# A change to a kernel

A Trainium2 kernel in raw Bass. Each change is traced through the code before it is run; then its result is given, and at the end why.

## The inputs

From the reference program:

~~~python
D_MODEL = 1024
BATCH = 1
SEQ = 256
DEPTH = 2
GRID_W = 64
CTX_LEN = 256
N_MOD = 9
D_FF = 2816
EPS = 1e-6
ROPE_BASE = 10000.0
RET_WIDTH = D_MODEL // 2
RET_HEADS = 4
RET_HEAD_DIM = RET_WIDTH // RET_HEADS
RET_CHUNK = 128
S5_WIDTH = D_MODEL - RET_WIDTH
S5_GROUP = 16
S5_GROUPS = S5_WIDTH // S5_GROUP
S5_STATE = 64
S5_DT_MIN = 0.001
S5_DT_MAX = 0.1
AB_IN_WIDTH = 4 * RET_WIDTH + S5_WIDTH
NA_HEADS = 16
NA_HEAD_DIM = D_MODEL // NA_HEADS
NA_KH_MAX = 8
NA_KW = 16
NA_QBLOCK_W = 16
NA_KSPAN_W = 2 * NA_KW
NEG_INF = -1e30
kernel_name = "hybrid_retention_s5_natten_macaron_dit"
~~~

The reference program's inputs, by name, type and shape:

~~~text
x: float32 [1, 256, 1024]
c: float32 [1, 1024]
ctx: float32 [1, 256, 1024]
c_ctx: float32 [1024]
w_mod: float32 [2, 1024, 9216]
b_mod: float32 [2, 9216]
norm_g: float32 [2, 3, 1024]
ffn_w1: float32 [2, 2, 1024, 5632]
ffn_w2: float32 [2, 2, 2816, 1024]
w_in_ab: float32 [1, 1024, 2560]
w_out_ab: float32 [1, 1024, 1024]
ret_decay_logit: float32 [1, 2, 4]
s5_lam_re: float32 [1, 2, 32, 64]
s5_lam_im: float32 [1, 2, 32, 64]
s5_log_dt: float32 [1, 2, 32]
s5_b_re: float32 [1, 2, 32, 64, 16]
s5_b_im: float32 [1, 2, 32, 64, 16]
s5_c_re: float32 [1, 2, 32, 16, 64]
s5_c_im: float32 [1, 2, 32, 16, 64]
s5_d: float32 [1, 512]
s5_glu_w: float32 [1, 512, 512]
s5_glu_b: float32 [1, 512]
na_w_qkv: float32 [1, 1024, 3072]
na_w_o: float32 [1, 1024, 1024]
na_rpb: float32 [1, 16, 15, 31]
final_g: float32 [1024]
~~~

## The kernel

This version passes the check below. Parts that the changes do not touch are left out, as marked.

~~~python
from contextlib import ExitStack
import numpy as np
import concourse.bass as bass
from concourse import mybir
F32 = mybir.dt.float32
F32R = mybir.dt.float32r
ALU = mybir.AluOpType
ACT = mybir.ActivationFunctionType
AX = mybir.AxisListType
P = 128
D = 1024
KT = D // P
# ... lines 13 to 27 left out
SEGMENTS = (
    [(f"ffn0.{s}", n) for s, n in (("up0", 12), ("down0", 8), ("up1", 10), ("down1", 8))]
    + [("s5_in", 2), ("ret_in", 8), ("glu", 2), ("ab_out", 4)]
# ... lines 31 to 35 left out
BASE, SIZE, ORDER = {}, {}, []
_n = 0
for _name, _count in SEGMENTS:
    BASE[_name], SIZE[_name] = _n, _count
# ... lines 40 to 62 left out
C_IDENT, C_SWAP, C_COS, C_SIN, C_STEP, C_WINDOW = 0, 128, 256, 512, 768, 896
C_END = 960
def shape_constants():
    c = np.zeros((P, C_END), np.float32)
    c[:, C_IDENT:C_IDENT + P] = np.eye(P)
# ... lines 68 to 91 left out
def weight_tiles(x):
# ... lines 93 to 104 left out
    put("ret_in", w_in[:8])
    put("glu", column_tiles(x["s5_glu_w"][0], 256))
# ... lines 107 to 112 left out
def laid_out(x):
# ... lines 114 to 129 left out
    skip = np.zeros((32, 16, 32), np.float32)
    skip[np.arange(32), :, np.arange(32)] = x["s5_d"][0].reshape(16, 32).T
    out["s5_skip"] = skip.reshape(32, 512)
    b = np.stack([x["s5_b_re"][0], x["s5_b_im"][0]]).reshape(2, 2, 16, 2, 64, 16)
    out["s5_b"] = b.transpose(3, 4, 0, 2, 1, 5).reshape(P, 1024)
    c = np.stack([x["s5_c_re"][0], x["s5_c_im"][0]]).reshape(2, 2, 16, 2, 16, 64)
    out["s5_c"] = c.transpose(3, 5, 0, 2, 1, 4).reshape(P, 1024)
    out["decay"] = np.repeat(x["ret_decay_logit"][0].reshape(1, 8), P, 0)
    p, hd, r, c = np.ogrid[0:P, 0:NH, 0:6, 0:GRID_W]
    at = hd * RELH * RELW + (5 - p // GRID_W + r) * RELW - 48 + p % GRID_W + c
    rpb = x["na_rpb"].reshape(-1)
    out["na_bias"] = rpb[np.clip(at, 0, rpb.size - 1)].reshape(P, NH * 6 * GRID_W)
    return {n: np.ascontiguousarray(a) for n, a in out.items()}
def program(nc, i, out):
    with ExitStack() as ctx:
        def sem(name):
            return ctx.enter_context(nc.semaphore(name))
        def sbuf(name, shape, dt=F32, scope=ctx):
            return scope.enter_context(nc.sbuf_tensor(name, shape, dt))
        const = sbuf("const", [P, C_END])
        ones = sbuf("ones", [P, P])
        eps = sbuf("eps", [P, 1])
        mean_c = sbuf("mean_c", [P, 1])
        warm = sbuf("warm", [P, 1])
        std = sbuf("std", [P, 4])
        total = sbuf("total", [P, 4])
        rstd = sbuf("rstd", [P, 4])
        h = sbuf("h", [P, KT, T])
        a_hi = sbuf("a_hi", [P, KT, T], F32R)
        a_lo = sbuf("a_lo", [P, KT, T], F32R)
        w_raw = sbuf("w_raw", [P, 2, 2048])
        w_hi = sbuf("w_hi", [P, 2, 2048], F32R)
        w_lo = sbuf("w_lo", [P, 2, 2048], F32R)
        columns = sbuf("columns", [P, COLUMNS])
        bias_mod, gains, glu_b = columns[:, C_BIAS:C_GAIN], columns[:, C_GAIN:C_GLU], columns[:, C_GLU:C_COND]
        cond = sbuf("cond", [P, 2, D])
        half_pi = sbuf("half_pi", [P, 1])
        magic = sbuf("magic", [P, 1])
        cond_k = sbuf("cond_k", [P, KT, 2])
        modv = sbuf("modv", [P, 2 * CHUNKS, 2])
        mod_acc = sbuf("mod_acc", [P, 2, 2, 2])
        gain = sbuf("gain", [P, 2, KT])
        sq = sbuf("sq", [P, 2, T])
        sq_acc = sbuf("sq_acc", [P, T])
# ... lines 174 to 181 left out
        ps_sum = bank[3]
# ... lines 183 to 197 left out
        with ExitStack() as even:
# ... lines 199 to 202 left out
            with ExitStack() as s5:
                tcos = sbuf("tcos", [P, 2, 4, P], F32, s5)
                tsin = sbuf("tsin", [P, 2, 4, P], F32, s5)
                wb = sbuf("wb", [P, 4, 2, 4, 32], F32, s5)
                kt = sbuf("kt", [P, 2, 2, P], F32, s5)
# ... lines 208 to 214 left out
                cp = sbuf("cp", [P, 2, 2, 2, 10, 32], F32, s5)
                skip = sbuf("skip", [32, 16, 32], F32, s5)
# ... lines 217 to 246 left out
        hi_ready, lo_ready = sem("hi_ready"), sem("lo_ready")
        pe_done = sem("pe_done")
        ps_free = [sem("ps_free0"), sem("ps_free1")]
        mod_in = [sem("mod_in0"), sem("mod_in1")]
        h_in = [sem(f"h_in{n}") for n in range(KT // 2)]
        start_in = [sem(f"start_in{n}") for n in range(KT)]
        start_even, start_hi, start_lo = sem("start_even"), sem("start_hi"), sem("start_lo")
        start_product, start_copied, start_turned = sem("start_product"), sem("start_copied"), sem("start_turned")
        start_gain = sem("start_gain")
        mod_summed, mod_ready = sem("mod_summed"), sem("mod_ready")
        sil_ready, g_split = sem("sil_ready"), sem("g_split")
        sq_ready, sq_summed = sem("sq_ready"), sem("sq_summed")
        total_ready, std_ready = sem("total_ready"), sem("std_ready")
        rstd_ready, rstd_spread = sem("rstd_ready"), sem("rstd_spread")
        scaled_ready, a_hi_ready = sem("scaled_ready"), sem("a_hi_ready")
        a_ready, gain_ready = sem("a_ready"), sem("gain_ready")
        g_hi_ready, normed_lat = sem("g_hi_ready"), sem("normed_lat")
        dve_chain = sem("dve_chain")
        final_ready = sem("final_ready")
        s5_sem = {n: sem("s5_" + n) for n in (
            "rows", "loads", "skip", "act", "tanh", "sin", "b", "pads", "us_act", "wprod", "w", "cprod", "c", "present",
            "ang", "magic", "frac", "abs", "tables", "turned", "vt", "v", "kmm", "k", "rot", "z", "rates", "scan",
            "back", "x", "y", "gelu")}
        ret_sem = {n: sem("ret_" + n) for n in (
            "loads", "gam_in", "qk", "swapped", "rope", "gam", "exp1", "slope", "least", "cross", "exp2", "mask", "s", "p", "o",
            "osq", "kept", "gated", "sum", "std", "rstd", "spread", "mixed", "cast", "mix", "y_split", "ymix")}
        na_sem = {n: sem("na_" + n) for n in (
            "bias", "masked", "s", "added", "max", "exp", "recip", "scaled", "turned", "copied", "o",
            "hi", "mix")}
        out_stored = sem("out_stored")
        NORM_OF = (0, 2, 3, 5)
        FFN_T0 = (0, 0, 0, NCTX)
        NORM_T0 = (0, 0, 0, 0, 0, NCTX, NCTX)
        AFTER_NORM = ("ffn0.up0", "s5_in", "ffn1.up0", "ffn2.up0", "na_k", "ffn3.up0")
        def width(segment):
            if "down" in segment:
                return BLOCKS[int(segment[-1])] * P
            return 4 * 256 if segment == "glu" else 2048
        def g_base(segment):
            return 22 * int(segment[3]) + (BLOCKS[0] if segment.endswith("1") else 0)
        def segment_of(n):
            for s in ORDER:
                if BASE[s] <= n < BASE[s] + SIZE[s]:
                    return s
# ... lines 291 to 302 left out
        back = normed[:].rearrange("p n (d r j) -> p n d r j", d=2, r=2)
# ... lines 304 to 329 left out
        def c_products(engine, b, to, x):
            qd = slice(4 * b, 4 * b + 4)
            for n, (p, z) in enumerate(x):
                c = c_in[:, p, qd, :].rearrange("p c (a k) -> p c a k", a=1).broadcast_to([P, 4, 4, 16])
                l = pows[:, z, qd, :].rearrange("p c (n a) -> p c n a", a=1).broadcast_to([P, 4, 4, 16])
                ins = engine.tensor_tensor(to[n].rearrange("p (c n k) -> p c n k", c=4, n=4), c, l, ALU.mult)
            return ins
        def c_combine(engine, b, ri, of, op):
            for g in range(2):
                at = slice(64 * g, 64 * g + 64)
                ins = engine.tensor_tensor(cp[at, b % 2, :, ri, 1:9, 16 * g:16 * g + 16],
# ... lines 341 to 343 left out
        def table(x, pair):
            b, ql = pair // 2, pair % 2
            return x[:, b % 2, 2 * ql:2 * ql + 2, :].rearrange("p d (a j) -> p d a j", a=1).broadcast_to([P, 2, 2, P])
        def mixer_loads(sp, segment):
# ... lines 348 to 350 left out
            if segment == "ret_in":
# ... lines 352 to 354 left out
                sp.dma_start(skip[:].rearrange("p q c -> p (q c)"), i["s5_skip"]).then_inc(s5_sem["skip"], 16)
# ... lines 356 to 364 left out
        def _(sp):
# ... lines 366 to 373 left out
            def fetch_weights(n, size, slot):
                if not early(n, 2):
                    sp.wait_ge(lo_ready, n - 1)
                src = i["tiles"][bass.ds(n, 1), :, 0:size].rearrange("a p c -> (a p) c")
                sp.dma_start(w_raw[:, slot, 0:size], src).then_inc(w_in[slot], 16)
            def body(segment, it, last):
                for slot in range(2):
# ... lines 381 to 383 left out
                    elif not (last and slot):
                        fetch_weights(n + 1, width(segment), 1 - slot)
                    elif segment_of(BASE[segment] + SIZE[segment]):
                        fetch_weights(n + 1, width(segment_of(BASE[segment] + SIZE[segment])), 0)
# ... lines 388 to 395 left out
            sp.dma_start(const[:, C_IDENT:C_IDENT + P], i["const"][:, C_IDENT:C_IDENT + P]).then_inc(ident_in, 16)
# ... lines 397 to 403 left out
            sp.dma_start(const[:, P:C_END], i["const"][:, P:C_END]).then_inc(const_in, 16)
# ... lines 405 to 425 left out
        def _(act):
            def split_hi(n, size, slot):
# ... lines 428 to 430 left out
                nc.scalar.activation(w_hi[:, slot, 0:size], w_raw[:, slot, 0:size], ACT.Copy).then_inc(hi_ready, 1)
            def up(segment):
                t0 = FFN_T0[int(segment[3])]
                opens = segment in AFTER_NORM
                def finish(it, slot):
# ... lines 436 to 439 left out
                    nc.scalar.activation(g, gated[:, slot, t0:T], ACT.Copy).then_inc(g_hi_ready, 1)
                def body(it, last):
                    for slot in range(2):
                        nxt = width(segment) if not (last and slot) else width(segment_of(BASE[segment] + SIZE[segment]))
                        split_hi(BASE[segment] + 2 * it + slot + 1, nxt, 1 - slot)
                        finish(it, slot)
                if opens:
                    split_hi(BASE[segment] + 2, width(segment), 0)
# ... lines 448 to 466 left out
            def down(segment):
# ... lines 468 to 470 left out
                def step(t, slot, first=False):
                    if segment == "ab_out" and t == 0:
                        pass
                    elif not (isinstance(t, int) and t == tiles - 1):
                        split_hi(BASE[segment] + t + 1, width(segment), 1 - slot)
                    elif nxt:
                        split_hi(BASE[segment] + t + 1, width(nxt), 0)
# ... lines 478 to 520 left out
            def begin():
                def start_rows(m):
# ... lines 523 to 525 left out
                    nc.scalar.activation(start_row[:, m % 2, :], bank[m % 2][:, 0:2 * P], ACT.Copy).then_inc(start_copied, 1)
# ... lines 527 to 540 left out
                nc.scalar.activation(w_hi[:, 0, 0:512], w_raw[:, 0, 0:512], ACT.Copy).then_inc(start_hi, 1)
                nc.scalar.activation(w_hi[:, 0, 512:2048], w_raw[:, 0, 512:2048], ACT.Copy).then_inc(hi_ready, 1)
# ... lines 543 to 571 left out
            def mixer0():
                S, R = s5_sem, ret_sem
                base = BASE["ret_in"]
                norm(1)
                for j in range(2):
# ... lines 577 to 579 left out
                    for q in range(0, 2):
                        for s in range(4):
                            ins = nc.scalar.activation(
                                us[32 * s:32 * s + 32, 8 * j + q:8 * j + q + 5:4, :],
                                ps[j][32 * q:32 * q + 32, :, s::4], ACT.Copy)
                    ins.then_inc(S["us_act"], 1)
                def evacuate(j):
                    n = base + j
                    act.wait_ge(pe_done, n + 1)
                    p = ps[j % 2]
                    if j < 4:
                        nc.scalar.activation(qk[:, 2 * j:2 * j + 2, :], p[:, :, :], ACT.Copy).then_inc(R["qk"], 1)
                    elif j < 6:
                        nc.scalar.activation(vtok[:, :, (j - 4) * 256:(j - 3) * 256],
                                             p.rearrange("p a (b c) -> p (a b) c", b=2), ACT.Copy).then_inc(ps_free[j % 2], 1)
                    else:
                        nc.scalar.activation(gs[:, 2 * j - 12:2 * j - 10, :], p[:, :, :], ACT.Silu).then_inc(ps_free[j % 2], 1)
                def angles(b):
                    if b >= 2:
                        act.wait_ge(S["x"], 2 * b - 2)
                    for c in range(4):
                        ins = nc.scalar.activation(tsin[:, b % 2, c, :], const[:, C_STEP:C_STEP + P],
                                                   ACT.Copy, scale=turns[:, 4 * b + c:4 * b + c + 1])
# ... lines 603 to 605 left out
                def present_outputs(b):
# ... lines 607 to 609 left out
                    for ri in range(2):
                        for g in range(2):
                            at = slice(64 * g, 64 * g + 64)
                            ins = nc.scalar.activation(cp[at, b % 2, :, ri, 0::9, 16 * g:16 * g + 16],
                                                       c_in[at, ri, 4 * b:4 * b + 4, :].rearrange("p (q d) k -> p q d k", d=2),
                                                       ACT.Copy, scale=1.0 if ri == 0 else -1.0)
                    ins.then_inc(S["present"], 1)
                def scan_rates(pair):
                    if pair >= 2:
                        act.wait_ge(S["scan"], pair - 1)
                    for d in range(2):
                        ins = nc.scalar.activation(rates[:, pair % 2, d, :, 1:P],
                                                   ones[:, 1:P].rearrange("p (a j) -> p a j", a=1).broadcast_to([P, 2, P - 1]), ACT.Copy,
                                                   scale=r4[:, 2 * pair + d:2 * pair + d + 1])
                    ins.then_inc(S["rates"], 1)
                def sines(b):
                    act.wait_ge(S["frac"], b + 1)
                    nc.scalar.activation(tcos[:, b % 2], tsin[:, b % 2], ACT.Abs).then_inc(S["abs"], 1)
                    act.wait_ge(S["abs"], b + 1)
                    nc.scalar.activation(tsin[:, b % 2], tsin[:, b % 2], ACT.Sin, scale=-TWO_PI)
                    nc.scalar.activation(tcos[:, b % 2], tcos[:, b % 2], ACT.Sin, bias=half_pi[:, 0:1],
                                         scale=-TWO_PI).then_inc(S["tables"], 1)
                def turned(pair):
                    act.wait_ge(S["turned"], pair + 1)
                    nc.scalar.activation(vt[:, pair % 2].rearrange("p a b -> p (a b)"), bank[1 + pair % 2][:],
                                         ACT.Copy).then_inc(S["vt"], 1)
                def kernel_rows(pair):
                    b, ql = pair // 2, pair % 2
                    act.wait_ge(S["kmm"], 2 * b + 2)
# ... lines 639 to 646 stand in the diff
                    act.wait_ge(S["y"], pair + 1)
                    for t in range(4):
                        ins = nc.scalar.activation(y[32 * q:32 * q + 32, m, t::4],
                                                   bank[0][32 * t:32 * t + 32, q * P:(q + 1) * P], ACT.Gelu_apprx_tanh)
                    ins.then_inc(S["gelu"], 1)
                angles(0)
                present_outputs(0)
                scan_rates(0)
                scan_rates(1)
                split_hi(base + 1, 2048, 1)
                sines(0)
                evacuate(0)
                turned(0)
                turned(1)
                def slopes(hd):
                    act.wait_ge(R["loads"], 16)
                    act.wait_ge(R["gam"], 2)
                    act.wait_ge(S["v" if hd == 0 else "y"], 16)
                    nc.scalar.activation(decay_of[hd][:, 0, :], lag[:], ACT.Copy, scale=lg[4][:, 4 + hd:5 + hd]).then_inc(R["slope"], 1)
# ... lines 666 to 671 left out
                def keep(hd):
                    act.wait_ge(R["o"], hd + 1)
                    nc.scalar.activation(hsq[hd], ps_sum[:], ACT.Square).then_inc(R["osq"], 1)
                    nc.scalar.activation(heads[:, hd, :], ps_sum[:], ACT.Copy).then_inc(R["kept"], 1)
                def sigmoids(j):
                    act.wait_ge(pe_done, BASE["glu"] + j + 1)
# ... lines 678 to 681 left out
                for b in range(8):
                    if b:
                        gelu(2 * b - 1)
                    kernel_rows(2 * b)
                    kernel_rows(2 * b + 1)
                    split_hi(base + b + 2, 2048 if b < 6 else width("glu"), b % 2)
# ... lines 688 to 697 left out
                    gelu(2 * b)
# ... lines 699 to 708 left out
                gelu(15)
# ... lines 710 to 723 left out
                for hd in range(4):
                    act.wait_ge(R["mixed"], hd + 1)
                    nc.scalar.activation(a_hi[:, 4 + hd, :], heads[:, hd, :], ACT.Copy).then_inc(R["cast"], 1)
                down("ab_out")
            def mixer1():
                N = na_sem
                norm(4)
                for segment in ("na_k", "na_q", "na_v"):
                    for j in range(4):
# ... lines 733 to 737 left out
                        for m in range(2):
                            if segment == "na_q":
                                ins = nc.scalar.activation(
                                    q_t[:, 2 * j + m, :].rearrange("p (r c) -> p r c", c=GRID_W),
                                    p[:, m, NCTX:T].rearrange("p (r c) -> p r c", c=GRID_W)[:, :, ::-1],
                                    ACT.Copy, scale=0.125)
                            elif segment == "na_k":
                                ins = nc.scalar.activation(k_t[:, 2 * j + m, :], p[:, m, :], ACT.Copy)
                        if segment == "na_v":
                            ins = nc.scalar.activation(v_tok[:, :, j * 256:(j + 1) * 256],
                                                       p[:].rearrange("p a (b c) -> p (a b) c", b=2), ACT.Copy)
# ... lines 749 to 758 left out
                def copy_turned(j):
# ... lines 760 to 763 left out
                    nc.scalar.activation(prob_t[:, at:at + 2, :], ps[1][:, :, :], ACT.Copy).then_inc(N["copied"], 1)
                def high(tile):
                    act.wait_ge(N["o"], 4 * tile + 4)
                    nc.scalar.activation(
                        a_hi[:, tile, NCTX:T].rearrange("p (r c) -> p r c", c=GRID_W),
                        bank[tile % 2][:, 0:NLAT].rearrange("p (r c) -> p r c", c=GRID_W)[:, :, ::-1],
                        ACT.Copy).then_inc(N["hi"], 1)
# ... lines 771 to 792 left out
        def _(dve):
# ... lines 794 to 798 left out
            def split_lo(n, size, slot):
                dve.wait_ge(hi_ready, n + 1)
                nc.vector.tensor_tensor(w_lo[:, slot, 0:size], w_raw[:, slot, 0:size],
                                        w_hi[:, slot, 0:size].bitcast(F32), ALU.subtract).then_inc(lo_ready, 1)
# ... lines 803 to 825 left out
            def up(segment):
# ... lines 827 to 832 left out
                def low(j, slot):
                    dve.wait_ge(g_hi_ready, g_base(segment) + j + 1)
                    hi, lo = [x[:, bass.ds(j, 1), t0:T].rearrange("p a t -> p (a t)") for x in (g_hi, g_lo)]
                    nc.vector.tensor_tensor(lo, gated[:, slot, t0:T], hi.bitcast(F32), ALU.subtract).then_inc(g_split, 1)
                def body(it, last):
                    for slot in range(2):
                        nxt = width(segment) if not (last and slot) else width(segment_of(BASE[segment] + SIZE[segment]))
                        def between():
                            if not early(2 * it + slot, 1):
                                low(2 * it + slot - 1, 1 - slot)
                            split_lo(BASE[segment] + 2 * it + slot + 1, nxt, 1 - slot)
                        mod_beside(segment, it, slot, between)
                        gating(it, slot)
                if opens:
                    split_lo(BASE[segment] + 2, width(segment), 0)
                    gating(0, 0)
                    low(0, 0)
# ... lines 850 to 857 left out
                low(SIZE[segment] - 1, 1)
# ... lines 859 to 867 left out
            def down(segment):
# ... lines 869 to 876 left out
                def body(it, last):
                    for slot in range(2):
                        n = BASE[segment] + 2 * it + slot
                        def between():
                            if not (last and slot):
                                split_lo(n + 1, width(segment), 1 - slot)
                            elif nxt:
                                split_lo(n + 1, width(nxt), 1 - slot)
# ... lines 885 to 895 left out
            def norm(k_norm):
# ... lines 897 to 905 left out
                def scale(k):
                    nc.vector.tensor_tensor(scaled[:, k % 2, t0:T], h[:, k, t0:T], ps_sum[:, t0:T],
# ... lines 908 to 911 left out
                for k in range(KT):
# ... lines 913 to 917 left out
                    nc.vector.tensor_tensor(a_lo[:, k, t0:T], normed[:, k % 2, t0:T], a_hi[:, k, t0:T].bitcast(F32),
                                            ALU.subtract).then_inc(a_ready, 1)
                    if k < KT - 2:
                        scale(k + 2)
                    if k == 1:
                        split_lo(BASE[AFTER_NORM[k_norm]] + 1, 2048, 1)
            def begin():
                def scale(k):
                    nc.vector.tensor_tensor(scaled[:, k % 2, :], h[:, k, :], ps_sum[:], ALU.mult).then_inc(scaled_ready, 1)
# ... lines 927 to 935 left out
                nc.vector.tensor_tensor(w_lo[:, 0, 0:512], w_raw[:, 0, 0:512], w_hi[:, 0, 0:512].bitcast(F32),
                                        ALU.subtract).then_inc(start_lo, 1)
# ... lines 938 to 941 left out
                for k in range(KT):
# ... lines 943 to 954 left out
                    nc.vector.tensor_tensor(a_lo[:, k, :], normed[:, k % 2, :], a_hi[:, k, :].bitcast(F32),
                                            ALU.subtract).then_inc(a_ready, 1)
                    if k < KT - 2:
                        scale(k + 2)
                    if k == 0:
                        dve.wait_ge(hi_ready, 1)
                        nc.vector.tensor_tensor(w_lo[:, 0, 512:2048], w_raw[:, 0, 512:2048], w_hi[:, 0, 512:2048].bitcast(F32),
                                                ALU.subtract).then_inc(lo_ready, 1)
                    if k == 2:
                        split_lo(1, 2048, 1)
            def root_mean(k_norm):
                t0 = NORM_T0[k_norm]
                dve.wait_ge(sq_summed, KT * (k_norm + 1))
                parts = ps_sum[:, 0:4 * (3 if k_norm else KT // 2)].rearrange("p (n t) -> p t n", t=4)
# ... lines 969 to 971 left out
            def prepare(tile):
                S = s5_sem
                mul, add, sub = ALU.mult, ALU.add, ALU.subtract
# ... lines 975 to 981 left out
                def nearest(o, a):
                    ts(o, a, MAGIC, ALU.add)
                    ts(o, o, MAGIC, ALU.subtract)
# ... lines 985 to 1056 left out
                if tile == 5:
# ... lines 1058 to 1068 left out
                    for ri in range(2):
                        nc.vector.tensor_copy(wpows[:, ri, 0::2, ::-1], powers[:, ri, 0, :, 0:4])
                        nc.vector.tensor_copy(wpows[:, ri, 1::2, :], powers[:, ri, 1, :, 0:4])
# ... lines 1072 to 1084 left out
            def mixer0():
                S, R = s5_sem, ret_sem
                mul, add, sub = ALU.mult, ALU.add, ALU.subtract
                base = BASE["ret_in"]
                norm(1)
                for j in range(2):
                    if j:
                        split_lo(BASE["s5_in"] + j + 1, 2048, 1 - j)
# ... lines 1093 to 1100 left out
                def build_w(b):
                    qd = slice(4 * b, 4 * b + 4)
                    bs = [b_in[:, ri, qd, :].rearrange("p c (a k) -> p c a k", a=1).broadcast_to([P, 4, 4, 16])
                          for ri in range(2)]
                    ls = [wpows[:, ri, qd, :].rearrange("p c (n a) -> p c n a", a=1).broadcast_to([P, 4, 4, 16])
                          for ri in range(2)]
# ... lines 1107 to 1113 left out
                    if b:
                        dve.wait_ge(S["kmm"], 2 * b)
                    for ri, op in ((0, sub), (1, add)):
                        for g in range(2):
                            at = slice(64 * g, 64 * g + 64)
                            ins = nc.vector.tensor_tensor(wb[at, :, ri, :, 16 * g:16 * g + 16],
                                                          o[2 * ri][at], o[2 * ri + 1][at], op)
                    ins.then_inc(S["w"], 1)
                def build_c(b):
                    dve.wait_ge(S["w"], b + 1)
                    to = [prod[:, 256 * n:256 * n + 256] for n in range(4)]
                    c_products(nc.vector, b, to, ((0, 0), (1, 1), (0, 1), (1, 0))).then_inc(S["cprod"], 1)
# ... lines 1126 to 1128 left out
                    c_combine(nc.vector, b, 0, to[:2], add)
                    c_combine(nc.vector, b, 1, to[2:], sub).then_inc(S["c"], 1)
# ... lines 1131 to 1134 left out
                def rotate(pair):
# ... lines 1136 to 1145 left out
                    if pair:
                        dve.wait_ge(S["back"], pair)
# ... lines 1148 to 1150 left out
                def turn_back(pair):
                    dve.wait_ge(S["scan"], pair + 1)
                    if pair:
                        dve.wait_ge(S["x"], pair)
                    nc.vector.tensor_tensor(back[:, 0], zs[:], table(tcos, pair), mul)
                    nc.vector.tensor_tensor(back[:, 1], zs[:, :, ::-1, :], table(tsin, pair), mul).then_inc(S["back"], 1)
                    dve.wait_ge(S["back"], pair + 1)
                    if pair >= 2:
                        dve.wait_ge(S["y"], pair - 1)
                    for ri, op in ((0, sub), (1, add)):
                        ins = nc.vector.tensor_tensor(xs[:, pair % 2, :, ri, 1:P + 1], back[:, 0, :, ri, :], back[:, 1, :, ri, :], op)
                    ins.then_inc(S["x"], 1)
                def rope(j):
                    for m in range(2):
                        n = 2 * j + m
                        x, p = qk[:, n, NCTX:T], ps[j % 2][:, m, 0:NLAT]
                        dve.wait_ge(R["swapped"], n + 1)
                        nc.vector.tensor_tensor(p, p, const[:, C_SIN:C_SIN + NLAT], mul)
                        link(nc.vector.tensor_tensor(x, x, const[:, C_COS:C_COS + NLAT], mul))
                        nc.vector.tensor_tensor(x, x, p, add).then_inc(R["rope"] if m == 0 else ps_free[j % 2], 1)
                dve.wait_ge(S["pads"], 1)
# ... lines 1172 to 1185 stand in the diff
                        fraction(b + 1)
                        build_c(b + 1)
                    if b < 4:
                        rope(b)
                def mask(hd):
                    dve.wait_ge(R["slope"], hd + 1)
                    d = decay_of[hd]
                    nc.vector.scalar_tensor_tensor(d[:, 0, :], lag[:], lg[3][:, hd:hd + 1], d[:, 0, :], mul,
                                                   ALU.min).then_inc(R["least"], 1)
                    dve.wait_ge(R["cross"], hd + 1)
                    nc.vector.tensor_tensor(d[:, 1, :], d[:, 1, :], cross_of[hd], add)
                    dve.wait_ge(R["exp2"], hd + 1)
                    for t in range(2):
                        at = d[:, 0, 384 * t:384 * t + P]
                        ins = nc.vector.tensor_tensor(at, at, const[:, C_IDENT:C_IDENT + P], add)
                    ins.then_inc(R["mask"], 1)
                def weigh(hd):
                    dve.wait_ge(R["mask"], hd + 1)
                    dve.wait_ge(R["s"], hd + 1)
                    dve.wait_ge(R["o"] if hd else S["y"], hd if hd else 16)
                    d = decay_of[hd].rearrange("p n (t i) -> p n t i", t=2)
                    for t in range(2):
                        nc.vector.scalar_tensor_tensor(scores[:, t, :].rearrange("p (n i) -> p n i", n=2),
                                                       ps_all[:, 2 + t, :].rearrange("p (n i) -> p n i", n=2),
# ... lines 1210 to 1215 left out
                def y_mix(j):
                    dve.wait_ge(ps_free[j], (BASE["glu"] + j) // 2 + 1)
# ... lines 1218 to 1223 left out
                dve.wait_ge(S["gelu"], 16)
                dve.wait_ge(pe_done, BASE["glu"])
# ... lines 1226 to 1231 left out
                split_lo(BASE["glu"] + 1, width("glu"), 1)
# ... lines 1233 to 1237 left out
                split_lo(BASE["ab_out"], 2048, 0)
# ... lines 1239 to 1244 left out
                split_lo(BASE["ab_out"] + 1, 2048, 1)
# ... lines 1246 to 1248 left out
                dve.wait_ge(pe_done, BASE["glu"] + 2)
# ... lines 1250 to 1259 left out
            def pair_down(segment, k_norm, t0):
# ... lines 1261 to 1265 left out
                for j in range(SIZE[segment]):
                    if segment == "ab_out" and j == 0:
                        pass
                    elif j < SIZE[segment] - 1:
                        split_lo(BASE[segment] + j + 1, 2048, 1 - j % 2)
                    else:
                        split_lo(BASE[nxt], width(nxt), 0)
                    residual(BASE[segment] + j, j % 2, 2 * j, 2, t0)
            def mixer1():
# ... lines 1275 to 1277 left out
                window = const[:, C_WINDOW:C_WINDOW + GRID_W].rearrange("p (a c) -> p a c", a=1).broadcast_to([P, 24, GRID_W])
                for x in range(12):
                    if x:
                        split_lo(BASE["na_k"] + x + 1, 2048, (x + 1) % 2)
# ... lines 1282 to 1303 left out
                def low(tile):
                    dve.wait_ge(N["hi"], tile + 1)
                    nc.vector.tensor_tensor(
# ... lines 1307 to 1309 left out
                        ALU.subtract).then_inc(N["mix"], 1)
# ... lines 1311 to 1314 left out
                for j in range(PAIRS):
# ... lines 1316 to 1319 left out
                    if j >= 2 and j % 2 == 0:
                        low(j // 2 - 1)
                low(PAIRS // 2 - 1)
# ... lines 1323 to 1339 left out
            for k in range(KT):
                nc.vector.scalar_tensor_tensor(out_t[:, k, :], h[:, k, NCTX:T], gains[:, 48 + k:49 + k],
                                               ps_sum[:, NCTX:T], ALU.mult, ALU.mult).then_inc(final_ready, 1)
        @block.gpsimd
        def _(pool):
            def add_squares(k_norm):
                t0 = NORM_T0[k_norm]
                pool.wait_ge(sq_summed, KT * k_norm)
                for k in range(1, KT - 2):
                    pool.wait_ge(sq_ready, KT * k_norm + k + 1)
                    if k > 1:
                        pool.wait_ge(sq_summed, KT * k_norm + k)
                    nc.gpsimd.tensor_tensor(sq_acc[:, t0:T], sq[:, 0, t0:T] if k == 1 else sq_acc[:, t0:T],
                                            sq[:, k % 2, t0:T], ALU.add).then_inc(sq_summed, 2 if k == 1 else 1)
            def mixer0():
                S = s5_sem
                add_squares(1)
                pool.wait_ge(S["b"], 2)
                nc.gpsimd.memset(cp[:].rearrange("p a b c d e -> p (a b c d e)"), 0.0)
                nc.gpsimd.memset(stat[:], 0.0)
# ... lines 1360 to 1365 stand in the diff
            nc.gpsimd.memset(half_pi[:], float(np.pi / 2)).then_inc(set_done, 1)
            nc.gpsimd.memset(magic[:], MAGIC).then_inc(set_done, 1)
            for f in range(4):
                if f == 1:
                    mixer0()
                if f == 3:
                    mixer1()
                if f:
                    add_squares(NORM_OF[f])
            add_squares(6)
        @block.tensor
        def _(pe):
            def turn(dst, src, n=P):
                return pe.transpose(dst, src, const[0:n, C_IDENT:C_IDENT + n])
            def three(dst, w, x, start, stop_, before_lo=None):
                pe.matmul(dst, w[1], x[0], start=start, stop=False)
                pe.matmul(dst, w[0], x[0], start=False, stop=False)
# ... lines 1383 to 1385 left out
            def up(segment):
                t0 = FFN_T0[int(segment[3])]
                def body(it):
                    for slot in range(2):
                        pe.wait_ge(lo_ready, BASE[segment] + 2 * it + slot + 1)
                        pe.wait_ge(ps_free[slot], BASE[segment] // 2 + it)
                        w = [x[:, slot].rearrange("p (k h f) -> p k h f", k=KT, h=2) for x in (w_hi, w_lo)]
# ... lines 1393 to 1402 left out
            def down(segment):
# ... lines 1404 to 1406 left out
                with pe.Fori(0, SIZE[segment] // 2) as it:
                    for slot in range(2):
                        pe.wait_ge(lo_ready, BASE[segment] + 2 * it + slot + 1)
                        pe.wait_ge(ps_free[slot], BASE[segment] // 2 + it)
                        pe.wait_ge(g_split, g_end - 2)
                        w = [x[:, slot, 0:K * P].rearrange("p (k f) -> p k f", k=K) for x in (w_hi, w_lo)]
# ... lines 1413 to 1425 left out
            def sums(src, n, t0):
                for t in range(t0 // P, T // P):
                    mm = pe.matmul(ps_sum[:, 4 * n + t:4 * n + t + 1], src[:, t * P:(t + 1) * P], mean_c[:],
                                   start=True, stop=True)
                return mm
            def begin():
# ... lines 1432 to 1447 left out
                def first_products(slot, k):
                    if slot == 0:
                        if k == 0:
                            pe.wait_ge(start_lo, 1)
                        if k == 2:
                            pe.wait_ge(lo_ready, 1)
                        pe.wait_ge(a_hi_ready, k + 1)
                    elif k == 0:
                        pe.wait_ge(lo_ready, 2)
                    w = [x[:, slot].rearrange("p (k h f) -> p k h f", k=KT, h=2) for x in (w_hi, w_lo)]
# ... lines 1458 to 1487 left out
            def spread(k_norm):
                pe.wait_ge(rstd_ready, k_norm + 1)
                for t in range(NORM_T0[k_norm] // P, T // P):
                    mm = pe.matmul(ps_sum[:, t * P:(t + 1) * P], rstd[:, t:t + 1].broadcast_to([P, P]),
                                   const[:, C_IDENT:C_IDENT + P], start=True, stop=True)
                mm.then_inc(rstd_spread, 1)
            def opening(k_norm):
# ... lines 1495 to 1498 left out
                for slot, k in order:
                    if k == 0:
                        pe.wait_ge(lo_ready, n + slot + 1)
# ... lines 1502 to 1505 left out
                    w = [x[:, slot].rearrange("p (k h f) -> p k h f", k=KT, h=2) for x in (w_hi, w_lo)]
# ... lines 1507 to 1512 left out
            def mixer0():
# ... lines 1514 to 1517 left out
                def state_rows(x):
                    return x.rearrange("p n c -> p (n c)")
                def in_scan_order(x, d):
                    return x.rearrange("p (b j) -> p b j", b=2)[:, :, ::-1] if d else x
                def input_tile(j, part):
                    n, slot = BASE["ret_in"] + j, j % 2
                    if part == 0:
                        pe.wait_ge(lo_ready, n + 1)
                        pe.wait_ge(ps_free[slot], n // 2)
                    if j in (4, 5):
                        w = [x[:, slot].rearrange("p (k f) -> p k f", k=KT) for x in (w_hi, w_lo)]
# ... lines 1529 to 1533 left out
                    else:
                        w = [x[:, slot].rearrange("p (k m f) -> p k m f", k=KT, m=2) for x in (w_hi, w_lo)]
# ... lines 1536 to 1540 left out
                        mm.then_inc(pe_done, 1)
                def swaps(j):
                    pe.wait_ge(R["qk"], j + 1)
                    for m in range(2):
                        pe.matmul(ps[j % 2][:, m, 0:NLAT], const[:, C_SWAP:C_SWAP + P], qk[:, 2 * j + m, NCTX:T],
                                  start=True, stop=True).then_inc(R["swapped"], 1)
                def turn_w(pair):
                    ql = pair % 2
                    pe.wait_ge(S["w"], pair // 2 + 1)
                    if pair >= 2:
                        pe.wait_ge(S["rot"], pair - 1)
                    for n in range(4):
                        mm = turn(bank[1 + ql][:, n * P:(n + 1) * P],
                                  wb[:, 2 * ql:2 * ql + 2].rearrange("p d r s c -> p (d r) (s c)")[:, n])
                    mm.then_inc(S["turned"], 1)
                def inputs_to_state(pair):
                    pe.wait_ge(S["vt"], pair + 1)
                    for n in range(4):
# ... lines 1559 to 1582 stand in the diff
                    pe.wait_ge(S["k"], pair + 1)
                    if pair:
                        pe.wait_ge(S["gelu"], pair)
                    pe.matmul(o, kt[:, b % 2, ql, :], us[:, pair, :], start=True, stop=False)
                    pe.wait_ge(S["x"], pair + 1)
                    for d in range(2):
                        for ri in range(2):
                            lhs = state_rows(cp[:, b % 2, ql, ri, 1 + 4 * d:5 + 4 * d])
                            mm = pe.matmul(o, lhs, in_scan_order(xs[:, slot, d, ri, 0:P], d), start=False, stop=(d == 1 and ri == 1))
                    mm.then_inc(S["y"], 1)
                for part in range(2):
                    input_tile(0, part)
                pe.wait_ge(S["pads"], 1)
                turn_w(0)
                turn_w(1)
                inputs_to_state(0)
# ... lines 1599 to 1605 stand in the diff
                    qh, kh = qk[:, hd, :], qk[:, 4 + hd, :]
                    for t in range(2):
                        pe.matmul(ps_all[:, 2 + t, :], kh[:, t * P:(t + 1) * P], qh, start=True, stop=True)
                    for t in range(2):
                        mm = pe.matmul(bank[1][:, t * 256:(t + 1) * 256], kh[:, (2 + t) * P:(3 + t) * P], qh[:, 256:512],
                                       start=True, stop=True)
                    mm.then_inc(R["s"], 1)
                def head_out(hd):
                    pe.wait_ge(R["p"], hd + 1)
                    if hd:
                        pe.wait_ge(R["kept"], hd)
                    for t in (0, 2, 3, 1):
                        b = 0 if t < 2 else 256
                        mm = pe.matmul(ps_sum[:, b:512], vtok[:, t, hd * P:(hd + 1) * P], scores[:, t, b:512],
                                       start=(t == 0), stop=(t == 1))
                    mm.then_inc(R["o"], 1)
                def head_sum(hd):
# ... lines 1623 to 1627 left out
                def head_spread(hd):
# ... lines 1629 to 1631 left out
                    for t in range(4):
                        mm = pe.matmul(spread_to[hd][:, t * P:(t + 1) * P],
                                       hrstd[:, 4 * hd + t:4 * hd + t + 1].broadcast_to([P, P]),
                                       const[:, C_IDENT:C_IDENT + P], start=True, stop=True)
                    mm.then_inc(R["spread"], 1)
                def glu_tile(j):
                    n = BASE["glu"] + j
                    pe.wait_ge(lo_ready, n + 1)
                    w = [x[:, j, 0:1024].rearrange("p (k m f) -> p k m f", k=4, m=2) for x in (w_hi, w_lo)]
# ... lines 1641 to 1645 left out
                def out_tile(j, ks):
                    n = BASE["ab_out"] + j
                    pe.wait_ge(lo_ready, n + 1)
                    pe.wait_ge(ps_free[j], n // 2)
                    w = [x[:, j].rearrange("p (k m f) -> p k m f", k=KT, m=2) for x in (w_hi, w_lo)]
# ... lines 1651 to 1660 left out
                for b in range(8):
                    if b < 4:
                        swaps(b)
                    if b < 7:
                        input_tile(b + 1, 0)
                        turn_w(2 * b + 2)
                    outputs(2 * b)
                    if b < 7:
                        turn_w(2 * b + 3)
                        inputs_to_state(2 * b + 2)
                        input_tile(b + 1, 1)
                        inputs_to_state(2 * b + 3)
                    else:
                        for n in (6, 7):
                            pe.wait_ge(ps_free[n % 2], (BASE["ret_in"] + n) // 2 + 1)
                        pe.wait_ge(R["rope"], 4)
                        pe.wait_ge(S["rot"], 15)
# ... lines 1678 to 1685 stand in the diff
                glu_tile(0)
                head_scores(2)
                head_out(1)
                head_scores(3)
                head_out(2)
                pe.wait_ge(S["rot"], 16)
                pe.wait_ge(S["gelu"], 16)
                glu_tile(1)
                head_out(3)
                pe.wait_ge(R["p"], 4)
                for hd in range(4):
                    head_sum(hd)
                out_tile(0, (4, 5))
                pe.wait_ge(ps_free[1], (BASE["glu"] + 1) // 2 + 1)
                head_spread(0)
                head_spread(1)
                out_tile(0, (6, 7))
# ... lines 1703 to 1710 left out
            def pair_tile_from(segment, j):
                n, slot = BASE[segment] + j, j % 2
                pe.wait_ge(lo_ready, n + 1)
                pe.wait_ge(ps_free[slot], n // 2)
                w = [x[:, slot].rearrange("p (k m f) -> p k m f", k=KT, m=2) for x in (w_hi, w_lo)]
# ... lines 1716 to 1720 left out
            def pair_tile(segment, j, K, at, before=None, t0=0, lat=False):
                n, slot = BASE[segment] + j, j % 2
                pe.wait_ge(lo_ready, n + 1)
                pe.wait_ge(ps_free[slot], n // 2)
                w = [x[:, slot, 0:K * 256].rearrange("p (k m f) -> p k m f", k=K, m=2) for x in (w_hi, w_lo)]
# ... lines 1726 to 1732 left out
            def value_tile(segment, j):
                n, slot = BASE[segment] + j, j % 2
                pe.wait_ge(lo_ready, n + 1)
                pe.wait_ge(ps_free[slot], n // 2)
                w = [x[:, slot].rearrange("p (k f) -> p k f", k=KT) for x in (w_hi, w_lo)]
# ... lines 1738 to 1826 left out
~~~

## The check

Each version is built for the chip and then run in the instruction-level simulator with its race detector on. The run must end, and the outputs must be finite and agree with the reference within bounds. A version can fail by a data race, a semaphore race, a deadlock, NaN or inf, wrong values, a read of memory that it has not written, or a refusal by the build. The simulator fills memory that was never written with NaN and refuses most reads of bytes that still belong to an earlier tile.

## Change 1, to the kernel above

~~~diff
--- before.py
+++ after.py
@@ -639,8 +639,9 @@
                     if pair >= 4:
                         act.wait_ge(S["y"], pair - 3)
                     for s in range(4):
-                        at = 224 * ql + 32 * (3 - s)
-                        ins = nc.scalar.activation(kt[32 * s:32 * s + 32, b % 2, ql, :], ps_sum[0:32, at:at + P], ACT.Copy)
+                        at = 32 * (3 - s)
+                        ins = nc.scalar.activation(kt[32 * s:32 * s + 32, b % 2, ql, :],
+                                                   ps_sum[32 * ql:32 * ql + 32, at:at + P], ACT.Copy)
                     ins.then_inc(S["k"], 1)
                 def gelu(pair):
                     m, q = pair // 4, pair % 4
@@ -1172,14 +1173,11 @@
                 build_w(0)
                 fraction(0)
                 build_c(0)
-                split_lo(base + 1, 2048, 1)
                 for b in range(8):
                     rotate(2 * b)
                     turn_back(2 * b)
                     if b < 7:
                         build_w(b + 1)
-                    if b < 7:
-                        split_lo(base + b + 2, 2048 if b < 6 else width("glu"), b % 2)
                     rotate(2 * b + 1)
                     turn_back(2 * b + 1)
                     if b < 7:
@@ -1360,6 +1358,11 @@
                 pool.wait_ge(pe_done, BASE["s5_in"])
                 nc.gpsimd.memset(rates[:, :, :, :, 0:1], 0.0)
                 nc.gpsimd.memset(wb[:].rearrange("p a b c d -> p (a b c d)"), 0.0).then_inc(S["pads"], 1)
+                for j in range(1, 9):
+                    n, size, slot = BASE["ret_in"] + j, 2048 if j < 8 else width("glu"), j % 2
+                    pool.wait_ge(hi_ready, n + 1)
+                    nc.gpsimd.tensor_tensor(w_lo[:, slot, 0:size], w_raw[:, slot, 0:size],
+                                            w_hi[:, slot, 0:size].bitcast(F32), ALU.subtract).then_inc(lo_ready, 1)
             def mixer1():
                 add_squares(4)
             nc.gpsimd.memset(cond_pad[:].rearrange("p k c -> p (k c)"), 0.0).then_inc(set_done, 1)
@@ -1559,24 +1562,27 @@
                         mm = pe.matmul(bank[1 + pair % 2][:, n * P:(n + 1) * P], vt[:, pair % 2, n, :], in_scan_order(us[:, pair, :], n // 2),
                                        start=True, stop=True)
                     mm.then_inc(S["v"], 1)
-                def kernel_products(pair):
-                    b, ql = pair // 2, pair % 2
-                    at = 224 * ql
+                def kernel_products(b):
                     pe.wait_ge(S["c"], b + 1)
                     pe.wait_ge(S["present"], b + 1)
                     if b:
                         pe.wait_ge(S["k"], 2 * b)
-                    c = [cp[:, b % 2, ql, ri] for ri in range(2)]
-                    fwd = [wb[:, 2 * ql, ri, 3, :] for ri in range(2)]
-                    bwd = [wb[:, 2 * ql + 1, ri, 0, :] for ri in range(2)]
+                    c = [[cp[:, b % 2, ql, ri] for ri in range(2)] for ql in range(2)]
+                    fwd = [[wb[:, 2 * ql, ri, 3, :] for ri in range(2)] for ql in range(2)]
+                    bwd = [[wb[:, 2 * ql + 1, ri, 0, :] for ri in range(2)] for ql in range(2)]
+                    to = [ps_sum[32 * ql:32 * ql + 32] for ql in range(2)]
                     for ri in range(2):
-                        pe.matmul(ps_sum[0:32, at:at + 96], bwd[ri], state_rows(c[ri][:, 6:9]), start=(ri == 0), stop=(ri == 1))
-                    pe.matmul(ps_sum[0:32, at + 96:at + 224], fwd[0], state_rows(c[0][:, 0:4]), start=True, stop=False)
-                    pe.matmul(ps_sum[0:32, at + 96:at + 224], fwd[1], state_rows(c[1][:, 0:4]), start=False, stop=False)
+                        for ql in range(2):
+                            pe.matmul(to[ql][:, 0:96], bwd[ql][ri], state_rows(c[ql][ri][:, 6:9]), start=(ri == 0), stop=(ri == 1))
                     for ri in range(2):
-                        pe.matmul(ps_sum[0:32, at + 96:at + 128], bwd[ri], c[ri][:, 9, :], start=False, stop=False)
-                    pe.matmul(ps_sum[0:32, at + 96:at + 128], const[0:32, C_IDENT:C_IDENT + 32], skip[:, pair, :],
-                              start=False, stop=True).then_inc(S["kmm"], 1)
+                        for ql in range(2):
+                            pe.matmul(to[ql][:, 96:224], fwd[ql][ri], state_rows(c[ql][ri][:, 0:4]), start=(ri == 0), stop=False)
+                    for ri in range(2):
+                        for ql in range(2):
+                            pe.matmul(to[ql][:, 96:128], bwd[ql][ri], c[ql][ri][:, 9, :], start=False, stop=False)
+                    for ql in range(2):
+                        pe.matmul(to[ql][:, 96:128], const[0:32, C_IDENT:C_IDENT + 32], skip[:, 2 * b + ql, :],
+                                  start=False, stop=True).then_inc(S["kmm"], 1)
                 def outputs(pair):
                     b, ql, slot = pair // 2, pair % 2, pair % 2
                     o = bank[0][:, (pair % 4) * P:(pair % 4) * P + P]
@@ -1599,7 +1605,6 @@
                 inputs_to_state(1)
                 pe.wait_ge(S["skip"], 16)
                 kernel_products(0)
-                kernel_products(1)
                 def head_scores(hd):
                     if hd:
                         pe.wait_ge(R["p"], hd)
@@ -1678,8 +1683,7 @@
                         head_scores(0)
                     outputs(2 * b + 1)
                     if b < 7:
-                        kernel_products(2 * b + 2)
-                        kernel_products(2 * b + 3)
+                        kernel_products(b + 1)
                 head_scores(1)
                 head_out(0)
                 pe.wait_ge(R["y_split"], 1)
~~~

### Trace

1. The hunks in order.
   - ACT `kernel_rows`: the source moves from `ps_sum[0:32, 224*ql+...]` to `ps_sum[32*ql:32*ql+32, at:at+P]`, with at = 96, 64, 32, 0.
   - DVE `mixer0`: `split_lo(base + 1, ...)` and the seven in-loop splits, tiles base+2 to base+8, are removed, each with its `dve.wait_ge(hi_ready, n + 1)` and its `lo_ready` increment.
   - Pool `mixer0`: eight subtracts into `w_lo` for j = 1..8 are added, each waiting on `hi_ready` and incrementing `lo_ready`.
   - PE `kernel_products(b)`: both pairs of a block in one call, outputs at partitions 0:32 and 32:64 of bank 3, `kmm` raised twice.
   - PE call sites: one call before the loop and one per trip.

2. Layout of the kernel products. For ql = 1 the matmuls write partitions 32:64, columns 0:96 and 96:224. `kernel_rows` reads 128 columns from 96, 64, 32 and 0, so columns 0:224, all written. The old form read the same columns shifted by 224. Each lhsT has 32 columns and the output starts at 32, a legal column-tile start. The ACT read starts at partition 32 and writes at 32*s, also quadrant starts.

3. Do the interleaved groups clear each other's bits? The Trainium skill, on the PSUM page, states that `first_mm` clears the whole bank over the written quadrants only. ql = 0 and ql = 1 sit in different quadrants. Inside one quadrant, columns 0:96 get start then accumulate and are complete before the fwd ri=0 start at 96:224. That start clears bits, not data, so 0:96 survives. The bwd column-9 products and the skip then add into 96:128, whose bits are set. The sums hold.

4. The skip operand is `skip[:, 2 * b + ql, :]`: pair 0 and 1 at b=0, 14 and 15 at b=7. It has K=32 from partition 0, matched by `const[0:32, ...]`. The two skip matmuls share a row tile and use different column tiles.

5. Counts of `kmm`: after block b it is 2b+2. ACT waits `S["kmm"], 2 * b + 2`; DVE `build_w(b)` waits 2b, so `wb` is not rewritten before block b-1 was multiplied. Both waits are met exactly when both pairs are done, since MATMULs complete in order.

6. Bank 3 reuse. `kernel_products(b)` waits `S["k"], 2 * b`: at b=1 that is 2, both row copies of block 0; at b=7 it is 14. Quadrant 1 is newly written; its earlier reader is DVE `scale(k)` of norm 1, whose `ps_sum` read already covered all partitions. `S["c"]` comes later on the same DVE queue. At the end, `head_out(0)` writes `ps_sum` only after R["p"], and `weigh(0)` waits `S["y"]` at 16, which follows `S["k"]` 16. Closed.

7. Operands of the Pool subtracts. All three tensors are in SBUF, two inputs of the same partitions, F32 views and an F32R output, as the DVE form had. Pool touches no PSUM. Slots: j=1 uses slot 1, j=2 slot 0, j=8 slot 0 with 1024 columns. The old code used `b % 2` for base+b+2, which is the same parity.

8. Does Pool overwrite `w_lo` before PE has read it? For j=1 it waits `hi_ready` at base+2. ACT `split_hi(base + 1, 2048, 1)` overwrites `w_hi` slot 1, so it must follow the PE read of tile base-1. The waits inside `split_hi` are left out, but the j=1 `us` copy ahead of it on ACT consumes that tile's result. For `w_raw`, SP waits `lo_ready` at n-1.

9. Can Pool deadlock? It waits only on `S["b"]`, `pe_done` at BASE["s5_in"], and `hi_ready`. The pads memset precedes the splits, so PE's wait on `S["pads"]` is met first. ACT's splits depend on `w_in` and PE progress, PE on `lo_ready`, Pool on ACT. No cycle appears.

10. `lo_ready` now has two incrementing engines. Does every meeting point have an order between them? First handover: tile base (s5_in has 2 tiles, so BASE["s5_in"]+2 = base) is still split by DVE: `split_lo(BASE["s5_in"] + j + 1, 2048, 1 - j)` with j=1, slot 0, bringing `lo_ready` from base to base+1. Tile base+1 is split by Pool.
    - Pool needs `hi_ready` base+2.
    - ACT's split of base+1 needs the DMA of base+1, for which SP waits `lo_ready` ≥ n-1 = base. That count is reached by the split of base-1.
    - PE finishing tile base-1 needs `lo_ready` base only.
    None of these needs DVE's split of tile base. Previously both were on the DVE queue, which ordered them.

11. Consequence with numbers: with `lo_ready` = base, DVE's subtract of tile base may still be unfinished when Pool's subtract of base+1 completes. The count becomes base+1. PE `input_tile(0, 0)` waits `lo_ready` at base+1 and would read `w_lo` slot 0 before DVE wrote it. SP's fetch of base+2 waits the same value and could overwrite `w_raw` slot 0 while DVE reads it. Either increment can meet the wait. Is there another edge from DVE to Pool? Pool's `S["b"]` wait and `pe_done` at BASE["s5_in"] both belong to earlier work as far as printed; the incrementer of "b" is left out. The left-out lines of `present_outputs` could carry some wait on DVE, but none is printed.

12. Middle trip: Pool j=2..8 are on one queue and each increments once, so in-between waits such as base+4 have Pool increments only. The eight Q7 cores join before an instruction's completion.

13. Second handover: Pool's split of base+8 (glu tile 0) against DVE's `split_lo(BASE["glu"] + 1, width("glu"), 1)`, tile base+9. DVE waits `pe_done` ≥ BASE["glu"] = base+8, meaning PE finished tile base+7, which needed `lo_ready` base+8. The DMA of base+9 needs `lo_ready` base+8 as well. Pool's split of base+8 raises it to base+9, and neither wait asks for that. DVE could therefore supply base+9, the value on which `glu_tile(0)` waits before reading slot 0. The six left-out DVE lines before that split could hold a wait that follows `glu_tile(0)`, but the printed ones do not.

14. Weighing: the PSUM rearrangement holds by quadrant-wise bits and unchanged `kmm` totals. The moved subtracts are legal in themselves, but the shared `lo_ready` lost the DVE queue's order at both ends, first at tiles base and base+1. In normal timing the values may well be right, since DVE's split usually precedes Pool's, so wrong numbers are less likely than a detector report. The forecast is a semaphore race on `lo_ready`; the remaining doubt is a left-out wait that orders DVE before Pool.

Verdict before the run: it fails with a semaphore race (chance of passing: 21 in 100).

### Result

The version failed with a semaphore race.

~~~text
SemaphoreRace: Pool (I-6344) increments semaphore 109:lo_ready from 41 to 42 and is not ordered after SP (I-279)'s wait for it >= 41, which can be met by DVE (I-3874) (incremented it to 41) and also by this update: on hardware the wait may pass after either.
~~~

## Trying a fix

Steps 10 and 11 found this: base is 40, DVE's tile 40 brings `lo_ready` to 41, SP's wait for tile 42 counts it, and Pool's tile 41 makes 42 unordered. Step 13's return handover, 49 to 50, gets the same cure: the new incrementer waits for the old count.

~~~diff
--- before.py
+++ after.py
@@ -1228,4 +1228,5 @@
                     ins = nc.vector.tensor_tensor(a_lo[:, 4 + m, :], y[:, m, :], a_hi[:, 4 + m, :].bitcast(F32), sub)
                 ins.then_inc(R["y_split"], 1)
+                dve.wait_ge(lo_ready, BASE["glu"] + 1)
                 split_lo(BASE["glu"] + 1, width("glu"), 1)
                 mask(1)
@@ -1359,4 +1360,5 @@
                 nc.gpsimd.memset(rates[:, :, :, :, 0:1], 0.0)
                 nc.gpsimd.memset(wb[:].rearrange("p a b c d -> p (a b c d)"), 0.0).then_inc(S["pads"], 1)
+                pool.wait_ge(lo_ready, BASE["ret_in"] + 1)
                 for j in range(1, 9):
                     n, size, slot = BASE["ret_in"] + j, 2048 if j < 8 else width("glu"), j % 2
~~~

Pool's increment to 42 now follows DVE's to 41, and DVE's to 50 follows Pool's to 49, so each counted value has one source. No cycle appears: `pads` is raised before Pool's wait, and Pool's tile 48 does not need DVE's tile 49. The remaining risk is a left-out DVE access that relied on the removed `hi_ready` waits, which the first race could hide. Chance of passing: 77 in 100.

The patched version passed the check.

The pass confirms the first handover: with Pool held until `lo_ready` is 41, the reported race is gone. The patch cures it and keeps all eight subtracts on Pool. It gives up Pool's overlap with DVE's subtract of tile 40, and DVE's overlap at tile 49 with Pool's of tile 48. No run tested the second wait alone, so its need is not proven. The patched version was not run on a chip.

## Why change 1 failed

A wait for at least a count tolerates an increment that it did not count if that increment is ordered after the wait, or after the increments that it counted. Before the change, DVE's queue, which the Trainium skill's tensor-engine page calls strict FIFO, gave the second order.

If Pool finished first on a chip, the count would not mean that DVE's tile was split. PE could read stale `w_lo` slot 0, and SP could overwrite `w_raw` slot 0. The report shows that no left-out line ordered DVE's increment before Pool's. Whether timing would let Pool finish first was not tried.

The trace in hindsight. The forecast was right, by the right cause. Steps 10 and 11 decided it: they placed the first handover at tiles base and base+1 and named SP's fetch as a wait that either increment could meet. Step 9's "It waits only on" is incomplete: Pool's `mixer0` first runs `add_squares(1)`, which also waits on `sq_ready` and `sq_summed`. These waits stood there before the change, and no deadlock was reported.

Steps 8, 11 and 13 leaned on left-out lines and said so. The result settles step 11's doubt: no left-out line orders Pool's update after SP's wait or after DVE's increment. The second handover, step 13, was not reported. The patched version orders it too, so its pass does not show whether a left-out line already did. That pass also supports steps 2 to 6 on the `ps_sum` rearrangement, in the simulator.

To carry over. When work that increments a counting semaphore moves to another engine, recount the value at each handover and check that the new engine's first increment is ordered after the old engine's last one, or after the waits that either could meet.
